# A change to a kernel

A Trainium2 kernel in raw Bass. Each change is traced through the code before it is run; then its result is given, and at the end why.

## The inputs

From the reference program:

~~~python
D_MODEL = 1024
BATCH = 1
SEQ = 256
DEPTH = 2
DEC_BATCH = 8
DEC_SEQ = 1
PAST_LEN = 2048
PAGE_SIZE = 128
N_AB = (DEPTH + 1) // 2
N_C = DEPTH // 2
MIX_WIDTH = D_MODEL
RWKV_WIDTH = MIX_WIDTH // 2
RWKV_HEAD_DIM = 64
RWKV_HEADS = RWKV_WIDTH // RWKV_HEAD_DIM
DECAY_LORA = 64
AAA_LORA = 64
GATE_LORA = 128
RWKV_SPLITS = (RWKV_WIDTH, 2 * RWKV_WIDTH, 3 * RWKV_WIDTH, 3 * RWKV_WIDTH + DECAY_LORA, 3 * RWKV_WIDTH + DECAY_LORA + AAA_LORA)
RWKV_PROJ = 3 * RWKV_WIDTH + DECAY_LORA + AAA_LORA + GATE_LORA
HGRN_WIDTH = MIX_WIDTH - RWKV_WIDTH
HGRN_EXPAND = 128
HGRN_HEADS = HGRN_WIDTH // HGRN_EXPAND
HGRN_PROJ = 4 * HGRN_WIDTH
AB_PROJ = RWKV_PROJ + HGRN_PROJ
SSM_INNER = 2 * D_MODEL
SSM_HEAD_DIM = 64
SSM_HEADS = SSM_INNER // SSM_HEAD_DIM
SSM_STATE = 128
SSM_GROUPS = 4
SSM_HPG = SSM_HEADS // SSM_GROUPS
CONV_WIDTH = 4
CONV_DIM = SSM_INNER + 2 * SSM_GROUPS * SSM_STATE
SSM_PROJ = SSM_INNER + CONV_DIM + SSM_HEADS
CHUNK = 64
PEER_HEADS = 8
PEER_TOPK = 16
~~~

The reference program's inputs, by name, type and shape:

~~~text
x_prompt: float32 [1, 256, 1024]
x_sample: float32 [8, 1, 1024]
state_rwkv_shift: float32 [1, 8, 1792]
state_rwkv: float32 [1, 8, 8, 64, 64]
state_hgrn: float32 [1, 8, 4, 128, 128]
state_ssm: float32 [1, 8, 32, 64, 128]
state_conv: float32 [1, 8, 3, 3072]
norm_mix: float32 [2, 1024]
norm_ffn: float32 [2, 1024]
norm_final: float32 [1024]
ab_w_in: float32 [1, 1024, 3840]
ab_w_out: float32 [1, 1024, 1024]
rwkv_mu: float32 [1, 1792]
rwkv_w0: float32 [1, 512]
rwkv_w_up: float32 [1, 64, 512]
rwkv_a0: float32 [1, 512]
rwkv_a_up: float32 [1, 64, 512]
rwkv_g_up: float32 [1, 128, 512]
rwkv_k_k: float32 [1, 512]
rwkv_k_a: float32 [1, 512]
rwkv_r_k: float32 [1, 8, 64]
rwkv_gn_w: float32 [1, 512]
rwkv_gn_b: float32 [1, 512]
hgrn_lower_bounds: float32 [1, 512]
hgrn_norm_w: float32 [1, 128]
ssm_w_in: float32 [1, 1024, 5152]
ssm_conv_w: float32 [1, 4, 3072]
ssm_conv_b: float32 [1, 3072]
ssm_dt_bias: float32 [1, 32]
ssm_a_log: float32 [1, 32]
ssm_d: float32 [1, 32]
ssm_norm_w: float32 [1, 2048]
ssm_w_out: float32 [1, 2048, 1024]
peer_w_q: float32 [2, 1024, 2048]
peer_sub_keys: float32 [2, 2, 8, 128, 128]
peer_u: float32 [2, 16384, 1024]
peer_v: float32 [2, 16384, 1024]
~~~

## The kernel

This version passes the check below. Parts that the changes do not touch are left out, as marked.

~~~python
from contextlib import ExitStack
import concourse.bass as bass
from concourse import mybir
F32 = mybir.dt.float32
F32R = mybir.dt.float32r
BF16 = mybir.dt.bfloat16
U32 = mybir.dt.uint32
ACT = mybir.ActivationFunctionType
ALU = mybir.AluOpType
AX_X = mybir.AxisListType.X
P = 128
D_MODEL = 1024
# ... lines 13 to 20 left out
        self.sem = nc.alloc_semaphore(name)
        self.at = 0
    def inc(self, ins, by=1):
        ins.then_inc(self.sem, by)
        self.at += by
        return self.at
# ... lines 27 to 64 left out
    def sb(self, ctx, name, shape, dt=F32):
        self.names += 1
        return ctx.enter_context(self.nc.sbuf_tensor(f"{name}_{self.names}", shape, dt))[:]
# ... lines 68 to 84 left out
    core.ident = core.sb(ctx, "ident", [P, P])
    core.ones = core.sb(ctx, "ones", [P, P])
    core.index_row = core.sb(ctx, "index_row", [P, P])
    core.index2 = core.sb(ctx, "index2", [P, P, 2], BF16)
    core.ident_bf = core.sb(ctx, "ident_bf", [P, P], BF16)
    core.sample_token = core.sb(ctx, "sample_token", [SAMPLE_ROWS, DEC], BF16)
    core.sample_head = core.sb(ctx, "sample_head", [SAMPLE_ROWS, PEER_HEADS], BF16)
# ... lines 92 to 109 left out
def rms_norm(core, x, weight, out, hi=None, lo=None, room=None):
# ... lines 111 to 116 left out
        half = KC // 2
# ... lines 118 to 173 left out
class Ring:
# ... lines 175 to 178 left out
        self.room, self.halves = core.shared(ctx, "weights_halves", [P, 2, RING, D_MODEL], F32R)
# ... lines 180 to 193 left out
    def make_hi(self, act, end):
        for n in range(self.next_hi, min(end, len(self.sources))):
# ... lines 196 to 199 left out
            act.copy(self.halves[:, 0, slot, :], self.raw[:, slot, :]).then_inc(self.hi_made, 1)
            self.next_hi = n + 1
    def make_lo(self, pool, end):
        for n in range(self.next_lo, min(end, len(self.sources))):
            slot = n % RING
            pool.wait_ge(self.hi_made, n + 1)
            pool.tensor_tensor(self.halves[:, 1, slot, :], self.raw[:, slot, :],
                               self.halves[:, 0, slot, :].bitcast(F32), ALU.subtract).then_inc(self.lo_made, 1)
# ... lines 208 to 214 left out
        last = len(rhs) - 1
        for half, side in ((0, 0), (0, 1), (1, 0)):
# ... lines 217 to 225 left out
def project(core, first, n, rhs_hi, rhs_lo, dst, parts=1, residual=False, beside=None, ahead=True):
# ... lines 227 to 276 left out
SETS = 2 * PEER_HEADS
# ... lines 278 to 328 left out
        last = dve.max(top[:, 0:8], values)
# ... lines 330 to 333 left out
        last = dve.match_replace(values, top[:, 0:8], values, LOWEST)
    link(last)
    for values, top, index in rows:
        last = dve.max(top[:, 8:16], values)
    link(last)
    for values, top, index in rows:
        last = dve.max_index(index[:, 8:16], top[:, 8:16], values)
# ... lines 341 to 365 left out
    for half in range(2):
        link(dve.tensor_tensor(c.hit, c.rank_f[:, half].unsqueeze(3).broadcast_to(shape), steps, ALU.is_equal))
        link(dve.tensor_tensor(c.hit, c.ids[:, :, half, :].unsqueeze(2).broadcast_to(shape), c.hit, ALU.mult))
        with core.nc.allow_low_precision(reason="one integer below 128 and zeros"):
# ... lines 370 to 379 left out
def peer(core, x, norm_w, sub_keys, first):
# ... lines 381 to 384 left out
    with ExitStack() as ctx:
# ... lines 386 to 397 left out
        rms_norm(core, x, norm_w, room.take([P, KC, T]), h_hi, h_lo, room=room)
# ... lines 399 to 427 left out
        with nc.Block() as block:
# ... lines 429 to 438 left out
            def _(pe):
# ... lines 440 to 464 left out
                for j in range(KEYS):
                    bank = (SETS + j) % RING
# ... lines 467 to 524 left out
            def _(act):
# ... lines 526 to 549 left out
                for j in range(KEYS):
                    bank = projected[(SETS + j) % RING]
# ... lines 552 to 663 left out
HALVES = SEQ // P
CHUNK = 64
CHUNKS = SEQ // CHUNK
RWKV_TILES = 4
# ... lines 668 to 706 left out
def sum_features(core, weights, src, banks, n, start=0, width=T):
# ... lines 708 to 712 left out
def head_norm(core, ones, o, scale, eps, finish, centre=False):
# ... lines 714 to 754 left out
AB_ORDER = [12, 13, 4, 5, 6, 7, 0, 1, 2, 3] + list(range(8, 12)) + list(range(14, AB_TILES))
LORA_BANKS = 5
def ab_project(core, d, first, par, mask, lora, gup, shift, p, last_rows, h_hi, h_lo, w, temp):
# ... lines 758 to 760 left out
    hidden, work, rate, key_scale, diff = (temp[name] for name in ("hidden", "work", "rate", "key_scale", "diff"))
    decay, grow, before, logs = (temp["logs4"][:, n] for n in range(4))
# ... lines 763 to 767 left out
    with ExitStack() as ctx:
# ... lines 769 to 773 left out
        inc = lambda name, ins: counts[name].inc(ins)
        sem = lambda name: counts[name].sem
        lora_bank = lambda n: lora_banks[n % LORA_BANKS][:, 0:T]
        with nc.Block() as block:
# ... lines 778 to 791 left out
            def _(pe):
                def small(n, weights, rhs):
# ... lines 794 to 873 left out
            def _(dve):
                link = Link(dve, core.dve_done)
                def mix(at):
                    u, bank = AB_ORDER[at], banks[at % RING]
# ... lines 878 to 926 left out
def rwkv_prompt(core, mask, w, out, state_out, aside):
# ... lines 928 to 930 left out
    with ExitStack() as ctx:
# ... lines 932 to 1057 left out
        with ExitStack() as ps:
            four = core.ring.scratch()[:, 0:4 * 512].rearrange("p (n f) -> p n f", n=4)
            state, grown = (four[:, n].rearrange("p (a j) -> p a j", a=RWKV_TILES) for n in (0, 1))
# ... lines 1061 to 1070 left out
            with nc.Block() as block:
                @block.tensor
                def _(pe):
                    for c in range(CHUNKS):
# ... lines 1075 to 1078 left out
                        for tile in range(RWKV_TILES):
                            pe.matmul(b_rhs[at, tile * P:(tile + 1) * P], ar[:, tile, half, 0, at], state[:, tile, :],
                                      start=True, stop=False, skip_group_check=True)
                            for hp in range(2):
                                cols = slice(tile * P + 64 * hp, tile * P + 64 * hp + 64)
                                last = pe.matmul(b_rhs[at, cols], quad[:, combo_of[hp, tile, half], 2, at],
                                                 toks[:, v_tok, half, cols], start=False, stop=hp == 1,
                                                 skip_group_check=True)
# ... lines 1087 to 1139 left out
def rwkv_sample(core, mask, w, out, state_in, state_out):
    nc = core.nc
    wide = [P, RWKV_TILES, DEC, 64]
    with ExitStack() as ctx:
        state = core.sb(ctx, "state", wide)
        new = core.sb(ctx, "new", wide)
        work = core.sb(ctx, "work", wide)
        values = core.sb(ctx, "values", wide)
        decay = core.sb(ctx, "decay", [P, RWKV_TILES, DEC])
# ... lines 1149 to 1177 left out
        with nc.Block() as block:
            @block.vector
            def _(dve):
                link = Link(dve, core.dve_done)
                for tile in range(RWKV_TILES):
                    dve.tensor_tensor(work[:, tile], got(reads[tile]), sample("b")[:, tile], ALU.mult)
                    last = dve.tensor_tensor(values[:, tile], got(spread[tile]), sample("key")[:, tile], ALU.mult)
                link(last)
                link(dve.tensor_tensor(new, new, work, ALU.subtract))
                link(dve.tensor_tensor(new, new, values, ALU.add))
                dve.tensor_tensor(work, new, mixed(0), ALU.mult)
        with nc.Block() as block:
            @block.tensor
            def _(pe):
                for tile in range(RWKV_TILES):
                    pe.matmul(reads[tile][:, :], core.block_ones, flat(work, tile), start=True, stop=True)
# ... lines 1194 to 1217 left out
HGRN_TILES = 4
LEVELS = 7
SMALLEST_LOG = 1.0842021724855044e-19
def hgrn_prompt(core, mask, values, q, key, logs, out, state_out, sample_reads):
    nc = core.nc
    flat = lambda a: a.rearrange("p t n -> p (t n)")
    with ExitStack() as ctx:
        att = core.sb(ctx, "att", [P, HALVES, HGRN_TILES, P])
        with ExitStack() as local:
# ... lines 1227 to 1229 left out
            masked = core.sb(local, "masked", [P, 2, HALVES, HGRN_TILES, P])
# ... lines 1231 to 1239 left out
            with nc.Block() as block:
                @block.vector
                def _(dve):
                    def gaps(level):
                        w = 1 << level
                        if level >= 2:
                            dve.wait_ge(core.tile_evicted.sem, scaled0 + level - 1)
                        g = flat(logs).rearrange("p (n j) -> p n j", j=2 * w)
                        to = gap[:, level % 2, :].rearrange("p (n j) -> p n j", j=2 * w)
                        middle = g[:, :, w - 1:w].broadcast_to((P, HGRN_TILES * SEQ // (2 * w), w))
                        dve.tensor_tensor(to[:, :, 0:w], middle, g[:, :, 0:w], ALU.subtract)
                        core.dve_done.inc(dve.tensor_tensor(to[:, :, w:2 * w], g[:, :, w:2 * w], middle, ALU.subtract))
# ... lines 1252 to 1263 left out
                    def cover(level, to, which):
# ... lines 1265 to 1268 left out
                        for half in range(HALVES):
                            last = dve.tensor_tensor(to[:, half], banks[2 * slot + half][:, :].rearrange(
                                "p (a j) -> p a j", a=4), which.broadcast_to((P, 4, P)), ALU.mult)
                        core.part_multiplied.inc(last)
                    gaps(0)
                    cover(-1, att, core.ident.unsqueeze(1))
                    gaps(1)
                    for level in range(LEVELS):
                        scale(level)
                        if level + 2 < LEVELS:
                            gaps(level + 2)
# ... lines 1280 to 1284 left out
                def _(act):
                    for level in range(LEVELS):
                        act.wait_ge(core.dve_done.sem, gap0 + level + 1)
                        core.act_done.inc(act.activation(gap[:, level % 2, :], gap[:, level % 2, :], ACT.Exp))
                @block.tensor
                def _(pe):
                    for n in range(LEVELS + 1):
# ... lines 1292 to 1295 left out
                        for half in range(HALVES):
# ... lines 1297 to 1315 left out
        decay = core.sb(ctx, "decay", [P, HGRN_TILES, SEQ])
        late = core.sb(ctx, "late", [P, HGRN_TILES, SEQ])
        toks = core.sb(ctx, "toks", [P, 2, HALVES, 512])
        state = core.sb(ctx, "state", [P, HGRN_TILES, P])
        halves = lambda a: a.rearrange("p t (h j) -> p (t h) j", h=HALVES)
        with nc.Block() as block:
            @block.vector
            def _(dve):
                g = halves(logs)
                dve.tensor_tensor(halves(late), g[:, :, P - 1:P].broadcast_to((P, 8, P)), g, ALU.subtract)
        with nc.Block() as block:
            @block.scalar
            def _(act):
                act.activation(decay, logs, ACT.Exp)
                act.activation(late, late, ACT.Exp)
        with nc.Block() as block:
            @block.vector
            def _(dve):
                dve.tensor_tensor(late, late, key, ALU.mult)
                dve.tensor_tensor(q, q, decay, ALU.mult)
        turned = core.banks(ctx, "turned", 4)
        done0 = core.pe_done.at
        with nc.Block() as block:
            @block.tensor
            def _(pe):
                for kind, src in enumerate((values, late)):
                    for half in range(HALVES):
# ... lines 1343 to 1354 left out
        with nc.Block() as block:
            @block.tensor
            def _(pe):
                for half in range(HALVES):
# ... lines 1359 to 1363 left out
                for half in range(HALVES):
                    if half:
                        pe.wait_ge(core.dve_done.sem, first_state + 1)
                    for tile in range(HGRN_TILES):
# ... lines 1368 to 1370 left out
                        if half:
                            last = pe.matmul(b_out[half][:, cols], state[:, tile, :], q[:, tile, half * P:(half + 1) * P],
# ... lines 1373 to 1375 left out
            def _(dve):
                dve.wait_ge(core.pe_done.sem, done0 + 1)
                core.dve_done.inc(dve.tensor_copy(state, b_state[0][:, :].rearrange("p (a j) -> p a j", a=4)))
                dve.wait_ge(core.pe_done.sem, done0 + 4)
                for tile in range(HGRN_TILES):
                    dve.scalar_tensor_tensor(state[:, tile, :], state[:, tile, :], decay[:, tile, SEQ - 1:SEQ],
                                             b_state[1][:, tile * P:(tile + 1) * P], ALU.mult, ALU.add)
            @block.scalar
            def _(act):
                for half in range(HALVES):
# ... lines 1386 to 1388 left out
        with nc.Block() as block:
            @block.sync
            def _(sp):
                core.stored.inc(sp.dma_start(state_out, state), 16)
                sp.wait_ge(core.stored.sem, core.stored.at)
def hgrn_sample(core, values, q, key, forget, state, state_out):
    nc = core.nc
    wide = [P, HGRN_TILES, DEC, P]
    with ExitStack() as ctx:
        work = core.sb(ctx, "work", wide)
        each = lambda a: a.unsqueeze(3).broadcast_to(tuple(wide))
        with ExitStack() as ps:
            banks = core.banks(ps, "spread", 8)
            done0 = core.pe_done.at
            with nc.Block() as block:
                @block.tensor
                def _(pe):
                    for n in range(8):
                        for s in range(4 * n, 4 * n + 4):
                            last = pe.matmul(banks[n][:, (s % 4) * P:(s % 4 + 1) * P],
                                             values[:, s // DEC, s % DEC:s % DEC + 1].broadcast_to((P, P)),
# ... lines 1410 to 1412 left out
                def _(dve):
                    core.wait_loads(dve)
                    link = Link(dve, core.dve_done)
                    link(dve.tensor_tensor(state, state, each(forget), ALU.mult))
                    for n in range(8):
                        dve.wait_ge(core.pe_done.sem, done0 + n + 1)
                        tile, b = n // 2, 4 * (n % 2)
                        last = dve.tensor_tensor(work[:, tile, b:b + 4, :], banks[n][:, :].rearrange(
                            "p (b v) -> p b v", b=4), each(key)[:, tile, b:b + 4, :], ALU.mult)
                    link(last)
                    dve.tensor_tensor(state, state, work, ALU.add)
    with nc.Block() as block:
        @block.sync
        def _(sp):
            core.stored.inc(sp.dma_start(state_out, state), 16)
    def reads(pe, bank, n):
        for s in range(4 * n, 4 * n + 4):
            pe.matmul(bank[:, s:s + 1], state[:, s // DEC, s % DEC, :], q[:, s // DEC, s % DEC:s % DEC + 1],
# ... lines 1431 to 1436 left out
def hgrn(core, par, mask, p, out, state_in, prompt_state, sample_state):
# ... lines 1438 to 1440 left out
    with ExitStack() as ctx:
# ... lines 1442 to 1445 left out
        small = core.sb(ctx, "small", [P, 3, HGRN_TILES, DEC])
        sample_states = core.sb(ctx, "sample_states", [P, HGRN_TILES, DEC, P])
        with ExitStack() as local:
            logf = core.sb(local, "logf", prompt)
            bound = core.sb(local, "bound", [P, 4, HGRN_TILES])
            with nc.Block() as block:
# ... lines 1452 to 1455 left out
                def _(act):
                    act.copy(q, p[:, 14:18, 0:SEQ])
                    act.copy(small[:, 0], p[:, 14:18, SEQ:T])
                @block.vector
                def _(dve):
                    dve.tensor_tensor(bound[:, 0], par("bound"), par("bound"), ALU.subtract)
            with nc.Block() as block:
                @block.scalar
                def _(act):
                    act.activation(bound[:, 1], bound[:, 0], ACT.Exp)
            with nc.Block() as block:
                @block.vector
                def _(dve):
# ... lines 1469 to 1471 left out
                    link(dve.tensor_tensor(bound[:, 2], bound[:, 0], bound[:, 0], ALU.subtract))
# ... lines 1473 to 1478 left out
                    dve.tensor_scalar(small[:, 1], forget[:, :, SEQ:T], -1.0, 1.0, ALU.mult, ALU.add)
                    dve.tensor_copy(small[:, 2], forget[:, :, SEQ:T])
# ... lines 1481 to 1491 left out
        reads = hgrn_sample(core, p[:, 22:26, SEQ:T], small[:, 0], small[:, 1], small[:, 2], sample_states, sample_state)
# ... lines 1493 to 1501 left out
def mixer_ab(core, x, d, norm, first):
    nc = core.nc
    with ExitStack() as ctx:
# ... lines 1505 to 1514 left out
        core.block_ones = mask[:, MASK_BLOCKS, :]
        with ExitStack() as local:
            w = {name: core.sb(local, name, [P, RWKV_TILES, T]) for name in ("logw", "gate", "kk", "b", "bonus")}
            w["ar"] = core.sb(local, "ar", [P, RWKV_TILES, HALVES, 2, P])
# ... lines 1519 to 1521 left out
            with ExitStack() as inner:
# ... lines 1523 to 1525 left out
                for name in ("work", "rate", "key_scale"):
# ... lines 1527 to 1549 left out
HEADS = 32
# ... lines 1551 to 1565 left out
ROWS = 3 * HEADS
CONV_BANKS = 5
STACK = 2 * HEADS + DEC
def mixer_ssm(core, x, d, norm, first):
    nc = core.nc
    with ExitStack() as ctx:
        causal = core.sb(ctx, "causal", [P, 1, P])
# ... lines 1573 to 1578 left out
        with ExitStack() as local:
            c = core.sb(local, "c", [P, CONV_TILES, T])
            s = {"log_sum": core.sb(local, "log_sum", [ROWS, SEQ]),
                 "log_parts": core.sb(local, "log_parts", [ROWS, SEQ], BF16),
                 "pick": core.sb(local, "pick", [ROWS, HEADS]),
                 "pick_bf": core.sb(local, "pick_bf", [ROWS, HEADS], BF16),
                 "expand": core.sb(local, "expand", [ROWS, INNER], BF16),
                 "end_diagonal": core.sb(local, "end_diagonal", [HEADS, HALVES, HEADS]),
                 "a_all": core.sb(local, "a_all", [P, DEC, HEADS])}
# ... lines 1588 to 1590 left out
            with ExitStack() as inner:
# ... lines 1592 to 1597 left out
                with nc.Block() as block:
                    @block.sync
                    def _(sp):
                        for at in range(0, ROWS, HEADS):
                            core.load(sp, w_dt[:, :, at:at + HEADS], d["ssm_w_dt"])
                            core.load(sp, heads[at:at + HEADS, 0:2], d["ssm_heads"])
                        core.load(sp, rows, d["conv_in"])
                        core.load(sp, params, d["ssm_params"])
                        core.load(sp, causal, d["masks"][:, MASK_CAUSAL:MASK_CAUSAL + 1, :])
# ... lines 1607 to 1614 left out
            ssm_scan(core, d, causal, par, c, xdt, s, states, z, y, c_mask)
# ... lines 1616 to 1620 left out
def ssm_project(core, d, first, par, h, h_hi, h_lo, scan, z, c, rows, next_rows, tails, w_dt, heads, s, xdt, states,
# ... lines 1622 to 1625 left out
    log_sum, log_parts, end_diagonal = s["log_sum"], s["log_parts"], s["end_diagonal"]
    with ExitStack() as ctx:
# ... lines 1628 to 1633 left out
        a_diagonal = core.sb(ctx, "a_diagonal", [HEADS, DEC, HEADS])
        banks = core.banks(ctx, "projected", 8)
        small, spread = banks[CONV_BANKS], banks[CONV_BANKS + 1:8]
# ... lines 1637 to 1640 left out
        inc = lambda name, ins: counts[name].inc(ins)
        sem = lambda name: counts[name].sem
        with nc.Block() as block:
# ... lines 1644 to 1653 left out
            def _(pool):
                pool.wait_ge(core.loaded.sem, loads0)
                for j in range(TAPS - 1):
                    w = par("conv_w")[:, j * CONV_TILES:(j + 1) * CONV_TILES].unsqueeze(2)
                    last = pool.tensor_tensor(term[:, j], rows[:, :, j, :], w.broadcast_to((P, CONV_TILES, DEC)), ALU.mult)
# ... lines 1659 to 1661 left out
                inc("term_made", pool.tensor_tensor(
                    term[:, 0], term[:, 0], par("conv_b").unsqueeze(2).broadcast_to((P, CONV_TILES, DEC)), ALU.add))
# ... lines 1664 to 1667 left out
            def _(pe):
                pe.wait_ge(core.loaded.sem, loads0)
                for m in range(SSM_TILES):
# ... lines 1671 to 1679 left out
                    if m == 0:
                        for k in range(KC):
                            last = pe.matmul(small[0:ROWS, 0:T], w_dt[:, k, :], h[:, k, :], start=k == 0, stop=k == KC - 1)
                        inc("dt_summed", last)
                    if m == 25:
                        pe.wait_ge(sem("a_placed"), 1)
                        inc("a_spread", pe.matmul(small[:, 0:DEC * HEADS], core.ones[0:HEADS, :],
# ... lines 1687 to 1696 left out
            def _(act):
# ... lines 1698 to 1701 left out
                act.activation(heads[:, 2:3], heads[:, 1:2], ACT.Exp)
                ring.make_hi(act, first + RING)
                for m in range(SSM_TILES):
                    ring.make_hi(act, min(first + m + RING, end))
                    if m == 2:
                        act.wait_ge(sem("size_made"), 1)
                        inc("size_exp", act.activation(rest[:, 0:SEQ], rest[:, 0:SEQ], ACT.Exp, scale=-1.0))
                        inc("size_exp", act.activation(a, a, ACT.Exp, scale=-1.0))
                    if m == 16:
                        act.wait_ge(sem("log_made"), 1)
                        inc("a_made", act.activation(a, log_a[:, SEQ:T], ACT.Exp))
                    if m == 27:
                        act.wait_ge(sem("a_spread"), 1)
                        inc("a_ready", act.copy(s["a_all"], small[:, 0:DEC * HEADS].rearrange("p (b h) -> p b h", b=DEC)))
# ... lines 1716 to 1718 left out
                    bank = banks[m % CONV_BANKS]
                    if m < CONV_TILES:
                        act.activation(c[:, m, 0:SEQ], bank[:, 0:SEQ], ACT.Identity, bias=par("conv_b", m),
                                       scale=par("conv_w", (TAPS - 1) * CONV_TILES + m))
                        act.copy(tails[:, m, :], bank[:, SEQ - TAPS + 1:SEQ])
                        inc("evicted", act.copy(next_rows[:, m, TAPS - 2, :], bank[:, SEQ:T]))
                    else:
                        inc("evicted", act.activation(z[:, m - CONV_TILES, :], bank[:, 0:T], ACT.Silu))
            @block.vector
            def _(dve):
# ... lines 1729 to 1746 left out
                dve.tensor_copy(s["expand"].rearrange("p (h v) -> p h v", h=HEADS),
                                s["pick_bf"].unsqueeze(2).broadcast_to((ROWS, HEADS, 64)))
                dve.wait_ge(core.loaded.sem, loads0)
                dve.wait_ge(sem("dt_summed"), 1)
                link(dve.tensor_scalar(log_a, small[0:ROWS, 0:T], heads[:, 0:1], None, ALU.add))
# ... lines 1752 to 1784 left out
                for n, (parts, whole, left) in enumerate(((log_parts, log_sum, rest[:, 0:SEQ]), (dt_parts, dt, rest))):
                    mid, low = slice(HEADS, 2 * HEADS), slice(2 * HEADS, ROWS)
                    link(dve.tensor_copy(parts, whole))
                    link(dve.tensor_tensor(left, whole, parts, ALU.subtract))
# ... lines 1789 to 1791 left out
                    link(dve.tensor_tensor(left[low], left[low], parts[low], ALU.subtract))
                    link(dve.tensor_copy(parts[low], left[low]))
                    conv(14 + 2 * n)
                for half in range(HALVES):
                    at = half * P + P - 1
                    last = dve.tensor_scalar(end_diagonal[:, half, :], core.ident[0:HEADS, 0:HEADS],
                                             log_sum[0:HEADS, at:at + 1], None, ALU.mult)
# ... lines 1799 to 1802 left out
                inc("a_placed", dve.tensor_tensor(
                    a_diagonal, a[0:HEADS].unsqueeze(2).broadcast_to((HEADS, DEC, HEADS)),
                    core.ident[0:HEADS, 0:HEADS].unsqueeze(1).broadcast_to((HEADS, DEC, HEADS)), ALU.mult))
# ... lines 1806 to 1816 left out
def ssm_scan(core, d, causal, par, c, xdt, s, states, z, y, c_mask):
    nc, ring = core.nc, core.ring
    log_sum, log_parts, expand, end_diagonal, a_all = (
        s[name] for name in ("log_sum", "log_parts", "expand", "end_diagonal", "a_all"))
    pick, pick_bf = s["pick"], s["pick_bf"]
    squares = xdt
    room = Room(ring.scratch())
    x_late = room.take([P, HALVES, INNER])
    b_tok = room.take([P, HALVES, 512])
    inside = room.take([P, HALVES, GROUPS, P])
    halves = [slice(0, P), slice(P, 2 * P)]
    with ExitStack() as own:
        x_tok = core.sb(own, "x_tok", [P, HALVES, INNER])
        x_stack = core.sb(own, "x_stack", [STACK, INNER], F32R)
# ... lines 1831 to 1841 stand in the diff
        columns_hi = stack_room.bitcast(F32R)
        banks = core.banks(own, "scan", 8)
        outer, row_banks, y_bank, wide, reading = banks[0:2], banks[2:4], banks[4], banks[5], banks[6]
# ... lines 1845 to 1851 stand in the diff
        inc = lambda name, ins: counts[name].inc(ins)
        sem = lambda name: counts[name].sem
        stored0 = core.stored.at
        loaded0 = [k.at - 16 for k in core.state_loaded]
        jobs = [(x_tok, half, q, xdt, 4 * q) for half in range(HALVES) for q in range(4)]
        jobs += [(b_tok, half, 0, c, 16) for half in range(HALVES)]
        job_bank = lambda n: (y_bank, wide, reading)[n % 3]
        with nc.Block() as block:
            @block.sync
            def _(sp):
                for b in range(DEC):
                    sp.wait_ge(sem("updated"), GROUPS * (b + 1))
                    core.state_stored[b % SSM_SLOTS].inc(
                        sp.dma_start(d["ssm_sample"][:, b, :], states[:, b % SSM_SLOTS, :]), 16)
                    if b >= 1 and b - 1 + SSM_SLOTS < DEC:
                        n = b - 1 + SSM_SLOTS
                        sp.wait_ge(core.state_stored[n % SSM_SLOTS].sem, 16 * (n // SSM_SLOTS))
                        sp.wait_ge(sem("token_out"), n - SSM_SLOTS + 1)
# ... lines 1870 to 1872 left out
                core.stored.inc(sp.dma_start(d["ssm_prompt"], state), 16)
            @block.tensor
            def _(pe):
                for half in range(HALVES):
                    pe.transpose(small[:, half * HEADS:(half + 1) * HEADS], log_sum[0:HEADS, halves[half]],
                                 core.ident[0:HEADS, 0:HEADS])
                inc("ends_spread", pe.matmul(small[:, 64:64 + HALVES * HEADS], core.ones[0:HEADS, :],
                                             end_diagonal.rearrange("p a h -> p (a h)"), start=True, stop=True))
                for n, (dst, half, q, src, at) in enumerate(jobs):
                    if n >= 3:
                        pe.wait_ge(sem("late_made"), n - 2)
                    for i in range(4):
                        last = pe.transpose(job_bank(n)[:, i * P:(i + 1) * P], src[:, at + i, halves[half]], core.ident)
                    inc("tok_turned", last)
                    if n == 3:
                        for half in range(HALVES):
                            for g in range(GROUPS):
                                last = pe.matmul(row_banks[half][:, g * P:(g + 1) * P], c[:, 16 + g, halves[half]],
                                                 c[:, 20 + g, halves[half]], start=True, stop=True)
                        inc("cb_made", last)
                pe.wait_ge(sem("upper_made"), 2)
                pe.wait_ge(sem("stack_made"), 1)
# ... lines 1895 to 1901 left out
                def spread(b, g):
                    n = GROUPS * b + g
                    if n >= 2:
                        pe.wait_ge(sem("updated"), n - 1)
                    if g == 0:
                        pe.wait_ge(sem("b_masked"), b + 1)
                    inc("outer_made", pe.matmul(outer[g % 2][:, :], b_masked[:, b % 2, g * P:(g + 1) * P],
                                                x_stack[:, g * 512:(g + 1) * 512], start=True, stop=True))
                def outputs(b, g):
                    pe.wait_ge(sem("updated"), GROUPS * b + g + 1)
                    last = pe.matmul(reading[0:GROUPS * DEC, :], c_mask[:, g, b, :],
                                     states[:, b % SSM_SLOTS, g * 512:(g + 1) * 512],
                                     start=b == 0 and g == 0, stop=b == DEC - 1 and g == GROUPS - 1,
                                     skip_group_check=True)
                    if g == GROUPS - 1:
                        inc("token_out", last)
# ... lines 1918 to 1930 stand in the diff
                        pe.wait_ge(sem("carry_used"), g + 1)
                    elif g:
                        pe.wait_ge(sem("state_ended"), g)
                    else:
                        pe.wait_ge(sem("tok_copied"), len(jobs))
                        pe.wait_ge(sem("late_made"), 8)
                    inc("state_added", pe.matmul(wide[:, :], b_tok[:, half, g * P:(g + 1) * P],
                                                 x_late[:, half, g * 512:(g + 1) * 512], start=True, stop=True))
                def grow(g):
# ... lines 1940 to 1943 left out
                    for i in range(4):
                        at = (4 * g + i) * P
                        last = pe.matmul(small[:, i * P:(i + 1) * P], expand[:, at:at + P], log_parts[:, halves[1]],
                                         start=True, stop=True)
                    inc("grow_made", last)
                def outcome(n):
                    half, g = work[n]
# ... lines 1951 to 1955 left out
                    for h in range(8):
                        last = pe.matmul(y_bank[64 * (h % 2):64 * (h % 2) + 64, (h // 2) * P:(h // 2 + 1) * P],
                                         x_tok[:, half, (8 * g + h) * 64:(8 * g + h + 1) * 64], decay[:, n % 2, h, :],
                                         start=True, stop=True)
                    inc("y_made", last)
                def carry(g):
                    pe.wait_ge(sem("state_begun"), g + 1)
                    for tile in range(4 * g, 4 * g + 4):
                        last = pe.matmul(wide[:, (tile % 4) * P:(tile % 4 + 1) * P], state[:, tile * P:(tile + 1) * P],
                                         c[:, 20 + g, halves[1]], start=True, stop=True)
# ... lines 1966 to 1969 left out
                for n, (half, g) in enumerate(work):
                    if n + 1 < len(work):
# ... lines 1972 to 1984 left out
                pe.wait_ge(sem("read_copied"), 1)
                pe.wait_ge(sem("grow_exp"), GROUPS)
                for i in range(4):
                    last = pe.transpose(small[:, 32 * i:32 * i + 32], read_rows[:, i * P:(i + 1) * P],
                                        core.ident[0:GROUPS * DEC, 0:GROUPS * DEC])
                inc("read_turned", last)
            @block.scalar
            def _(act):
                def mask_token(b):
                    if b >= 2:
                        act.wait_ge(sem("outer_made"), GROUPS * (b - 1))
                    inc("b_masked", act.activation(b_masked[:, b % 2, :], b_stack, ACT.Copy, scale=pick[0:STACK, b:b + 1]))
                def square(g):
                    at = slice(4 * g, 4 * g + 4)
                    act.wait_ge(sem("gated"), g + 1)
                    inc("squared", act.activation(squares[:, at, 0:SEQ], y[:, at, 0:SEQ], ACT.Square))
                act.wait_ge(core.stored.sem, stored0)
                act.wait_ge(sem("late_ready"), 1)
                inc("late_exp", act.activation(late, late, ACT.Exp))
                inc("late_exp", act.activation(last_end, last_end, ACT.Exp))
                act.wait_ge(sem("stack_cleared"), 1)
                act.copy(columns_hi[:, 0:16, 0:DEC], xdt[:, :, SEQ:T])
                inc("upper_made", act.copy(columns_hi[:, 16:20, 0:DEC], c[:, 16:20, SEQ:T]))
                act.copy(columns_hi[:, 16:20, HEADS:HEADS + DEC], c[:, 16:20, SEQ:T])
                inc("upper_made", act.copy(columns_hi[:, 0:16, 2 * HEADS:STACK], xdt[:, :, SEQ:T]))
                for n, (dst, half, q, src, at) in enumerate(jobs):
                    act.wait_ge(sem("tok_turned"), n + 1)
                    inc("tok_copied", act.copy(dst[:, half, q * 512:(q + 1) * 512], job_bank(n)[:, :]))
                for q in range(5):
                    act.wait_ge(sem("row_turned"), q + 1)
                    to = x_stack[:, q * 512:(q + 1) * 512] if q < 4 else b_stack
                    inc("row_copied", act.copy(to, outer[q % 2][0:STACK, :]))
                act.wait_ge(sem("row_copied"), 5)
                mask_token(0)
                mask_token(1)
# ... lines 2020 to 2027 stand in the diff
                            act.wait_ge(sem("y_copied"), 2 * g - 2)
                        inc("grow_exp", act.activation(grown[:, g % 2, :], small[:, :], ACT.Exp))
                        if g:
                            square(g - 1)
                act.wait_ge(sem("token_out"), DEC)
                inc("read_copied", act.copy(read_rows, reading[0:GROUPS * DEC, :]))
                square(GROUPS - 1)
                act.wait_ge(sem("gated"), GROUPS + 1)
                inc("squared", act.activation(squares[:, :, SEQ:T], y[:, :, SEQ:T], ACT.Square))
            @block.gpsimd
            def _(pool):
                def add_up(g):
                    at = 4 * g
                    pool.wait_ge(sem("squared"), g + 1)
                    inc("paired", pool.tensor_tensor(squares[:, at:at + 2, 0:SEQ], squares[:, at:at + 2, 0:SEQ],
                                                     squares[:, at + 2:at + 4, 0:SEQ], ALU.add))
                    pool.wait_ge(sem("paired"), g + 1)
                    inc("summed", pool.tensor_tensor(squares[:, at, 0:SEQ], squares[:, at, 0:SEQ],
                                                     squares[:, at + 1, 0:SEQ], ALU.add))
                pool.wait_ge(core.stored.sem, stored0)
                for n, (half, g) in enumerate(work):
                    b, slot = n, n % SSM_SLOTS
                    pool.wait_ge(core.state_loaded[slot].sem, loaded0[slot] + 16 * (b // SSM_SLOTS + 1))
                    s = states[:, slot, :].rearrange("p (h v) -> p h v", h=HEADS)
                    inc("decayed", pool.tensor_tensor(
                        s, s, a_all[:, b, :].unsqueeze(2).broadcast_to((P, HEADS, 64)), ALU.mult))
                    pool.wait_ge(sem("gaps_exp"), n + 1)
                    inc("weighted", pool.tensor_tensor(decay[:, n % 2], decay[:, n % 2],
                                                       inside[:, half, g:g + 1, :].broadcast_to((P, 8, P)), ALU.mult))
                    if half == 0 and g:
                        add_up(g - 1)
                add_up(GROUPS - 1)
                pool.wait_ge(sem("squared"), GROUPS + 1)
                groups = squares[:, :, SEQ:T].rearrange("p (g i) b -> p g i b", g=GROUPS)
                inc("paired", pool.tensor_tensor(groups[:, :, 0:2], groups[:, :, 0:2], groups[:, :, 2:4], ALU.add))
                pool.wait_ge(sem("paired"), GROUPS + 1)
                inc("summed", pool.tensor_tensor(groups[:, :, 0], groups[:, :, 0], groups[:, :, 1], ALU.add))
            @block.vector
# ... lines 2066 to 2081 stand in the diff
                        dve.wait_ge(sem("outer_made"), GROUPS * b + g + 1)
                        s = states[:, b % SSM_SLOTS, g * 512:(g + 1) * 512]
                        inc("updated", dve.tensor_tensor(s, outer[g % 2][:, :], s, ALU.add))
                def begin_state(g):
                    dve.wait_ge(sem("state_added"), 2 * g + 1)
                    inc("state_begun", dve.tensor_copy(state[:, g * 512:(g + 1) * 512], wide[:, :]))
                def scale_state(g):
                    heads = state[:, g * 512:(g + 1) * 512].rearrange("p (h v) -> p h v", h=8)
                    inc("end_scaled", dve.tensor_tensor(
                        heads, heads, last_end[:, 8 * g:8 * g + 8].unsqueeze(2).broadcast_to((P, 8, 64)), ALU.mult))
                def end_state(g):
                    s = state[:, g * 512:(g + 1) * 512]
# ... lines 2094 to 2096 left out
                def gate(g):
# ... lines 2098 to 2103 left out
                    inc("gated", dve.tensor_tensor(y[:, at, 0:SEQ], y[:, at, 0:SEQ], z[:, at, 0:SEQ], ALU.mult))
                def finish(n):
                    half, g = work[n]
                    to = y[:, 4 * g:4 * g + 4, halves[half]]
# ... lines 2108 to 2110 left out
                        dve.wait_ge(sem("grow_exp"), g + 1)
                        inc("carry_used", dve.tensor_tensor(carried, wide[:, :], carried, ALU.mult))
                        dve.wait_ge(sem("carry_used"), g + 1)
                    dve.wait_ge(sem("y_made"), n + 1)
                    if half:
                        inc("y_copied", dve.tensor_tensor(to, four(y_bank[:, :]), four(carried), ALU.add))
                    else:
                        inc("y_copied", dve.tensor_copy(to, four(y_bank[:, :])))
# ... lines 2119 to 2127 stand in the diff
                                  ALU.subtract)
                inc("stack_made", dve.tensor_tensor(columns_hi[:, 16:20, 2 * HEADS:STACK], c[:, 16:20, SEQ:T],
                                                    stack_room[:, 16:20, 0:DEC], ALU.subtract))
                dve.wait_ge(sem("late_exp"), 2)
                for n in range(8):
                    half, q = jobs[n][1:3]
                    dve.wait_ge(sem("tok_copied"), n + 1)
                    inc("late_made", dve.tensor_tensor(
                        x_late[:, half, q * 512:(q + 1) * 512].rearrange("p (h v) -> p h v", h=8),
                        job_bank(n)[:, :].rearrange("p (h v) -> p h v", h=8),
                        late[:, half, 8 * q:8 * q + 8].unsqueeze(2).broadcast_to((P, 8, 64)), ALU.mult))
                dve.wait_ge(sem("cb_made"), 1)
                for half in range(HALVES):
                    last = dve.tensor_tensor(inside[:, half], four(row_banks[half][:, :]),
# ... lines 2142 to 2154 stand in the diff
                        update(n + 1)
                    finish(n)
                    if half:
                        scale_state(g)
                        if g < GROUPS - 1:
                            gate(g)
                end_state(GROUPS - 1)
                gate(GROUPS - 1)
                y_sample, z_sample, skipped = y[:, :, SEQ:T], z[:, :, SEQ:T], xdt[:, :, SEQ:T]
                link(dve.tensor_tensor(skipped, c[:, 0:INNER_TILES, SEQ:T],
                                       par("skip").unsqueeze(2).broadcast_to((P, INNER_TILES, DEC)), ALU.mult))
                dve.wait_ge(sem("read_turned"), 1)
                for i in range(4):
                    last = dve.tensor_tensor(y[:, i:INNER_TILES:4, SEQ:T],
                                             small[:, 32 * i:32 * i + 32].rearrange("p (g b) -> p g b", b=DEC),
                                             xdt[:, i:INNER_TILES:4, SEQ:T], ALU.add)
                link(last)
                inc("gated", dve.tensor_tensor(y_sample, y_sample, z_sample, ALU.mult))
def ssm_out(core, par, squares, y, hi, lo, root, x, first):
# ... lines 2174 to 2176 left out
    with ExitStack() as ctx:
# ... lines 2178 to 2183 left out
        inc = lambda name, ins: counts[name].inc(ins)
        sem = lambda name: counts[name].sem
        stored0 = core.stored.at
        with nc.Block() as block:
# ... lines 2188 to 2213 left out
            def _(pool):
                def make_lo(g):
                    pool.wait_ge(sem("hi_made"), g + 1)
                    inc("lo_made", pool.tensor_tensor(lo[:, tiles(g), :], y[:, tiles(g), :],
                                                      hi[:, tiles(g), :].bitcast(F32), ALU.subtract))
# ... lines 2219 to 2319 left out
def ssm_back(r):
# ... lines 2321 to 2324 left out
    ssm = np.transpose(np.reshape(r["ssm_prompt"], (P, HEADS, 64)), (1, 2, 0))[None, None]
    s_ssm = np.transpose(np.reshape(r["ssm_sample"], (P, DEC, HEADS, 64)), (1, 2, 3, 0))[None]
# ... lines 2327 to 2329 left out
        core = Core(nc, ctx)
# ... lines 2331 to 2344 left out
        core.ring = Ring(core, ctx, sources)
# ... lines 2346 to 2382 left out
~~~

## The check

Each version is built for the chip and then run in the instruction-level simulator with its race detector on. The run must end, and the outputs must be finite and agree with the reference within bounds. A version can fail by a data race, a semaphore race, a deadlock, NaN or inf, wrong values, a read of memory that it has not written, or a refusal by the build. The simulator fills memory that was never written with NaN and refuses most reads of bytes that still belong to an earlier tile.

## Change 1, to the kernel above

~~~diff
--- before.py
+++ after.py
@@ -1831,11 +1831,13 @@
         b_stack = core.sb(own, "b_stack", [STACK, 512])
         b_masked = core.sb(own, "b_masked", [STACK, 2, 512], F32R)
         sum_tok = core.sb(own, "sum_tok", [P, HALVES, HEADS])
-        late = core.sb(own, "late", [P, HALVES, HEADS])
+        less_sum = core.sb(own, "less_sum", [P, HALVES, HEADS])
         last_end = core.sb(own, "last_end", [P, HEADS])
         grown = core.sb(own, "grown", [P, 2, 512])
         decay = core.sb(own, "decay", [P, 2, 8, P])
+        never = sum_tok.rearrange("p a h -> p (a h)").bitcast(BF16)
         state = core.sb(own, "state", [P, INNER])
+        late = state[:, 0:HALVES * HEADS].rearrange("p (a h) -> p a h", a=HALVES)
         read_rows = b_stack[0:GROUPS * DEC, :]
         columns = Room(decay.rearrange("p a h t -> p (a h t)"))
         stack_room = columns.take([P, INNER_TILES + GROUPS, STACK])
@@ -1845,7 +1847,7 @@
         small = banks[7]
         work = [(half, g) for g in range(GROUPS) for half in range(HALVES)]
         names = ("ends_spread", "cb_made", "row_turned", "row_copied", "b_masked", "tok_turned", "tok_copied", "late_ready", "late_exp",
-                 "late_made", "inside_made", "stack_cleared", "upper_made", "stack_made", "read_copied", "read_turned", "gated", "squared", "paired", "summed", "outer_made", "updated", "decayed", "token_out", "rows_made", "gaps_made",
+                 "late_made", "inside_made", "stack_cleared", "upper_made", "stack_made", "read_copied", "read_turned", "gated", "squared", "paired", "summed", "outer_made", "updated", "decayed", "token_out", "rows_made",
                  "gaps_exp", "weighted", "y_made", "y_copied", "state_added", "state_begun", "grow_made", "grow_exp",
                  "carry_made", "carry_used", "end_scaled", "state_ended")
         counts = {name: Count(nc, name) for name in names}
@@ -1918,13 +1920,16 @@
                 def log_rows(n):
                     half, g = work[n]
                     if n:
-                        pe.wait_ge(sem("gaps_made"), n)
+                        pe.wait_ge(sem("gaps_exp"), n)
                     else:
                         pe.wait_ge(sem("inside_made"), 1)
+                    for bank in row_banks:
+                        pe.matmul(bank[:, :], core.ident_bf, never.unsqueeze(1).broadcast_to((P, 4, P)), start=True,
+                                  stop=False, skip_group_check=True)
                     for h in range(8):
                         last = pe.matmul(row_banks[h // 4][:, (h % 4) * P:(h % 4 + 1) * P],
                                          pick_bf[:, 8 * g + h:8 * g + h + 1].broadcast_to((ROWS, P)),
-                                         log_parts[:, halves[half]], start=True, stop=True)
+                                         log_parts[:, halves[half]], start=False, stop=True, skip_group_check=True)
                     inc("rows_made", last)
                 def add(half, g):
                     if half:
@@ -2020,8 +2025,13 @@
                 for n, (half, g) in enumerate(work):
                     if 2 <= n + 1 < DEC:
                         mask_token(n + 1)
-                    act.wait_ge(sem("gaps_made"), n + 1)
-                    inc("gaps_exp", act.activation(decay[:, n % 2], decay[:, n % 2], ACT.Exp))
+                    act.wait_ge(sem("rows_made"), n + 1)
+                    if n >= 2:
+                        act.wait_ge(sem("y_made"), n - 1)
+                    for h in range(8):
+                        last = act.activation(decay[:, n % 2, h, :], row_banks[h // 4][:, (h % 4) * P:(h % 4 + 1) * P],
+                                              ACT.Exp, bias=less_sum[:, half, 8 * g + h:8 * g + h + 1])
+                    inc("gaps_exp", last)
                     if half == 0:
                         act.wait_ge(sem("grow_made"), g + 1)
                         if g >= 2:
@@ -2066,16 +2076,6 @@
             def _(dve):
                 link = Link(dve, core.dve_done)
                 four = lambda t: t.rearrange("p (a j) -> p a j", a=4)
-                def gaps(n):
-                    half, g = work[n]
-                    dve.wait_ge(sem("rows_made"), n + 1)
-                    if n >= 2:
-                        dve.wait_ge(sem("y_made"), n - 1)
-                    for h in range(8):
-                        last = dve.tensor_scalar(decay[:, n % 2, h, :],
-                                                 row_banks[h // 4][:, (h % 4) * P:(h % 4 + 1) * P],
-                                                 sum_tok[:, half, 8 * g + h:8 * g + h + 1], 0.0, ALU.subtract, ALU.min)
-                    inc("gaps_made", last)
                 def update(b):
                     dve.wait_ge(sem("decayed"), b + 1)
                     for g in range(GROUPS):
@@ -2119,9 +2119,11 @@
                 dve.wait_ge(core.stored.sem, stored0)
                 inc("stack_cleared", dve.memset(stack_room, 0.0))
                 dve.wait_ge(sem("ends_spread"), 1)
-                link(dve.tensor_copy(sum_tok, small[:, 0:64].rearrange("p (a h) -> p a h", a=HALVES)))
+                link(dve.tensor_scalar(less_sum, small[:, 0:64].rearrange("p (a h) -> p a h", a=HALVES), -1.0, None,
+                                       ALU.mult))
                 ends = small[:, 64:128].rearrange("p (a h) -> p a h", a=HALVES)
-                dve.tensor_tensor(late, ends, sum_tok, ALU.subtract)
+                dve.tensor_tensor(late, ends, less_sum, ALU.add)
+                dve.tensor_scalar(never, causal[:, 0, :], -1.0, 1e30, ALU.add, ALU.mult)
                 inc("late_ready", dve.tensor_copy(last_end, ends[:, 1]))
                 dve.wait_ge(sem("upper_made"), 1)
                 dve.tensor_tensor(columns_hi[:, 0:16, HEADS:HEADS + DEC], xdt[:, :, SEQ:T], stack_room[:, 0:16, 0:DEC],
@@ -2142,13 +2144,10 @@
                                              causal.broadcast_to((P, GROUPS, P)), ALU.mult)
                 inc("inside_made", last)
                 dve.wait_ge(sem("row_turned"), 5)
-                gaps(0)
                 update(0)
                 for n, (half, g) in enumerate(work):
                     if half == 0 and g:
                         end_state(g - 1)
-                    if n + 1 < len(work):
-                        gaps(n + 1)
                     if half == 0:
                         begin_state(g)
                     if n + 1 < DEC:
~~~

### Trace

**1. The hunks, in order.**
- Buffers: the tile `late` goes and `less_sum` [P,2,32] fp32 comes. `never` is `sum_tok` viewed as BF16. `late` becomes a view of `state[:, 0:64]`.
- Names: the count `gaps_made` goes.
- PE `log_rows`: the wait becomes `gaps_exp`. One bias matmul per row bank is added with `start=True`, and the eight row matmuls become `start=False`.
- ACT loop: eight `Exp` activations read `row_banks` directly with bias `less_sum`, after new waits on `rows_made` and `y_made`.
- DVE: `gaps` is removed.
- DVE: `less_sum`, `late` and `never` are computed in the setup.
- DVE: the calls `gaps(0)` and `gaps(n + 1)` are removed.

**2. Shapes and space.** `sum_tok` is 2·32 fp32 = 256 bytes per partition, which is 128 BF16 elements, so `never` is [P,128] and matches `causal[:, 0, :]`. `late` has HALVES·HEADS = 64 columns of `state`'s 2048. `less_sum` replaces a tile of the same size, so space does not grow.

**3. Are the new setup values right?** `less_sum` is −1 times the `small[:, 0:64]` columns, inside `link(...)`. `late` is `ends + less_sum`, the same difference as before. Each reader therefore gets a value written under its own name. `never` is (causal − 1)·1e30: 0 where causal is 1, −1e30 where it is 0, within BF16 range. `causal` was loaded in an earlier block, and the unchanged `inside` code reads it on this engine. The exact wait for that load is in left-out lines, apart from `dve.wait_ge(core.loaded.sem, loads0)` in `ssm_project`.

**4. Does `late` collide with `state`?** The write precedes `late_ready`, which sits on the later `tensor_copy(last_end, ...)` of the same queue. ACT exponentiates it and raises `late_exp`. DVE waits `late_exp` 2 and reads it eight times, raising `late_made` to 8. The first printed overwrite is `begin_state(0)`, which waits `state_added` 1. On PE, `add(0, 0)` takes the last branch, with `pe.wait_ge(sem("late_made"), 8)`, before raising that count. The chain late_made 8 → state_added 1 → `begin_state` protects the view. `carry` reads `state` only after `state_begun`.

**5. PSUM accumulation.** For each bank, `pe.matmul(bank[:, :], core.ident_bf, never...)` writes 4·128 = 512 fp32 columns, exactly one bank, on all 128 partitions. `start=True` clears that bank's bits and the write sets every column. The row matmuls that follow (K = 96, M = 128, N = 128) have `start=False`, so they add. The Trainium skill's PSUM page says a matmul without `first_mm` accumulates where the bit is set; all four column blocks have it set, and no second start reaches that bank until the next `log_rows`. Both operands are BF16 in both kinds of matmul. `ident_bf` is set up in left-out lines.

The moving operand is [P,4,128] with a zero step, against a 512-column output. The element counts agree, and a repeated read is an ordinary free-dimension step. No printed line shows the builder demanding equal rank.

**6. Values.** In `inside`, B is stationary and C moving, so partition is source s and column is target t; the causal mask multiplies in that orientation. `never` uses the same mask untransposed, since identity.T @ never = never. Element [s,t] becomes log_sum[t] + never[s,t], and the bias adds −log_sum[s]. Allowed entries give the same exponent as the old subtract, without a clamp that mattered only for rounding above zero. Forbidden ones give exp(−1e30) = 0, where the old code had exp(min(·,0)) times a zero in `inside`. No inf arises, and 0 times −1e30 inside the matmul is a finite zero.

**7. Row-bank hazards.** For n = 0, PE waits `inside_made` 1, which covers DVE's read of the `cb` results. ACT waits `rows_made` 1, reads both banks eight times, and raises `gaps_exp` to 1 on the last activation. `log_rows(1)` waits `gaps_exp` 1 before overwriting. For n = 4 it waits 4, and for the last, n = 7, it waits 7. ACT is strict FIFO, so the last activation covers the eight.

**8. The `decay` buffer.** Removing `gaps` drops DVE's `rows_made` and `y_made` waits; ACT now carries both. At n = 2, ACT waits `y_made` 1, the end of the reads of slot 0 by `outcome(0)`. At n = 7 it waits 6, so `outcome(5)` is finished with slot 1.

For n = 0 and 1 `decay` also holds `stack_room`: 20·72 = 1440 floats of 2048. DVE's old guard was `row_turned` 5. ACT's copy loop waits `row_turned` q + 1 for q up to 4, so it has passed 5, and PE printed `stack_made` ahead of the turning. Is there another overwriter? Pool's `weighted` follows `gaps_exp` n + 1. Whether `outcome` waits for `weighted` stands in left-out lines, and the change does not touch it.

**9. Does DVE lose an ordering it needed?** Its remaining work waits on its own counts: `update` on `outer_made` and `decayed`, `begin_state` on `state_added`, `finish` on `y_made`. None touches `row_banks` or `decay`. `less_sum` reaches ACT through inside_made → rows_made.

**10. Can the new PE–ACT dependency close a cycle?** `log_rows(n + 1)` needs `gaps_exp` n + 1, which is ACT trip n.
- Trip 0 needs only `rows_made` 1.
- Trip 1 comes after trip 0's tail, which waits `grow_made` 1. Its `mask_token(2)` waits `outer_made` 4, token 0's spread.
- Trip 5 needs `outer_made` 20 (tokens 0 to 4), `y_made` 4 (`outcome(3)`) and trip 4's tail: `grow_made` 3, `y_copied` 2, `gated` 2. `gate(1)` follows `finish(3)`.

The outcome and gate items belong to PE trips before 5. The placement of `grow` and `spread` in PE's loop is in lines 1972 to 1984, left out. A `grow(g)` queued behind `log_rows(2g + 2)` would block, but no printed line puts it there, and ACT consumes it in the half-0 trip.

**11. Weighing.** No printed reference to `gaps_made` remains. The riskiest new access is the `late` view inside `state`, closed by `pe.wait_ge(sem("late_made"), 8)` ahead of `state_added`. The residual doubt is the unseen order in PE's loop. The forecast is that the version passes.

Verdict before the run: it passes the check (chance of passing: 82 in 100).

### Result

The version passed the check. It also gave the right result on a Trainium2 chip.

## Why change 1 passed

A near version produced NaN or inf:

~~~text
NonfiniteError: dt.float32@scan_139_2_set+128:[[512, 128], [1, 128]]_acted has 990 nonfinite elements, 6.04248046875%
~~~

From that version to this one:

~~~diff
--- before.py
+++ after.py
@@ -1924,11 +1924,11 @@
                     else:
                         pe.wait_ge(sem("inside_made"), 1)
+                    for bank in row_banks:
+                        pe.matmul(bank[:, :], core.ident_bf, never.unsqueeze(1).broadcast_to((P, 4, P)), start=True,
+                                  stop=False, skip_group_check=True)
                     for h in range(8):
                         last = pe.matmul(row_banks[h // 4][:, (h % 4) * P:(h % 4 + 1) * P],
                                          pick_bf[:, 8 * g + h:8 * g + h + 1].broadcast_to((ROWS, P)),
-                                         log_parts[:, halves[half]], start=True, stop=False, skip_group_check=True)
-                    for bank in row_banks:
-                        last = pe.matmul(bank[:, :], core.ident_bf, never.unsqueeze(1).broadcast_to((P, 4, P)), start=False,
-                                         stop=True, skip_group_check=True)
+                                         log_parts[:, halves[half]], start=False, stop=True, skip_group_check=True)
                     inc("rows_made", last)
                 def add(half, g):
~~~

The place most easily broken is the sharing of each row bank by four row sums and one mask. The rule comes from the Trainium skill's PSUM page: a matmul with the first flag clears the written bits of the whole 2 KiB bank on the quadrants it writes, and one without it adds where a bit is set and overwrites where it is clear.

The version keeps one `start=True` per bank. The `never` matmul writes all 512 columns first, so every bit is set; the four row matmuls with `start=False` then add.

The near version gave each row matmul `start=True` and added the mask last with `start=False`. The fourth start in a bank left the bits of the first three column blocks clear, so the mask overwrote their log sums with 0 or -1e30. On allowed entries `Exp` then saw only the bias `less_sum`, minus the cumulated log, which grows positive and can overflow. The removed `gaps` had clamped with `ALU.min`; nothing does now.

The message names the activation's result for `scan_139_2_set+128`, a 128 by 128 block: bank 2 is `row_banks[0]`, and offset 128 is the second block, one of the overwritten three. Its 990 bad elements are 6.04% of 16384. That block 0 stayed finite through smaller sums is likely, not shown. The near version on a chip: not run.

The trace in hindsight. The forecast was right. Step 5 decided it: one start per bank, every column written by it, the row sums added after, and "no second start reaches that bank until the next `log_rows`". That is exactly the property the near version lacks.



Steps 3, 5, 8 and 10 leaned on left-out lines: the load wait for `causal`, the set-up of `ident_bf`, the waits in `outcome`, and the order of PE's loop. The pass settles that the loop does not deadlock in the simulator and that the build accepts the [P,4,128] operand against a 512-column output. The chip run gave the right result there too.

To carry over. When a bias or mask is added to PSUM by an extra matmul, count the `start=True` matmuls that reach each bank: on trn2 a later start in the same bank and quadrants makes the next `start=False` matmul overwrite the earlier columns instead of adding to them.
